# A change to a kernel

A Trainium2 kernel in Tile. Each change is traced through the code before it is run; then its result is given, and at the end why.

## The inputs

From the reference program:

~~~python
D_MODEL = 1024
BATCH = 1
SEQ = 1024
DEPTH = 1
DEC_BATCH = 1
DEC_SEQ = 32
PAST_LEN = 512
CHUNK = 64
N_META = 16
Q_BLOCK = 128
N_GROUPS = 4
GROUP_W = D_MODEL // N_GROUPS
HEAD_DIM = 64
N_HEADS = GROUP_W // HEAD_DIM
LRU_BLOCKS = 4
LRU_BW = GROUP_W // LRU_BLOCKS
LRU_C = 8.0
CONV_W = 4
D_FF = 2816
FFN_CONV = 3
ALPHA = (2.0 * DEPTH) ** 0.25
BETA_INIT = (8.0 * DEPTH) ** -0.25
LN_EPS = 1e-5
RMS_EPS = 1e-6
IN_SPLITS = (GROUP_W, GROUP_W,
             GROUP_W, GROUP_W, GROUP_W, N_HEADS,
             GROUP_W, GROUP_W, GROUP_W,
             GROUP_W, GROUP_W, GROUP_W, N_HEADS, N_HEADS, GROUP_W)
D_IN = 12 * GROUP_W + 3 * N_HEADS
STATE_NAMES = ('lru_conv', 'lru_h', 'fox_k', 'fox_v', 'fox_logf', 'sb_k', 'sb_v', 'dn_conv', 'dn_S', 'ffn_conv')
kernel_name = 'hybrid_streaming_encoder_step'
_first_inputs = setup_inputs
_narrow_inputs = setup_inputs
~~~

The reference program's inputs, by name, type and shape:

~~~text
x_prompt: float32 [1, 1024, 1024]
x_sample: float32 [1, 32, 1024]
state_lru_conv: float32 [1, 1, 3, 256]
state_lru_h: float32 [1, 1, 256]
cache_fox_k: float32 [1, 1, 512, 4, 64]
cache_fox_v: float32 [1, 1, 512, 4, 64]
cache_fox_logf: float32 [1, 1, 512, 4]
cache_sb_k: float32 [1, 1, 512, 4, 64]
cache_sb_v: float32 [1, 1, 512, 4, 64]
state_dn_conv: float32 [1, 1, 3, 768]
state_dn_S: float32 [1, 1, 4, 64, 64]
state_ffn_conv: float32 [1, 1, 2, 2816]
meta_tokens: float32 [16, 1024]
ln_in_g: float32 [1024]
ln_in_b: float32 [1024]
w_in: float32 [1, 1024, 3084]
b_in: float32 [1, 3084]
lru_conv_w: float32 [1, 4, 256]
lru_conv_b: float32 [1, 256]
lru_w_a: float32 [1, 4, 64, 64]
lru_b_a: float32 [1, 256]
lru_w_x: float32 [1, 4, 64, 64]
lru_b_x: float32 [1, 256]
lru_lambda: float32 [1, 256]
dn_conv_w: float32 [1, 4, 768]
dn_a_log: float32 [1, 4]
dn_dt_bias: float32 [1, 4]
dn_norm_g: float32 [1, 64]
grp_norm_g: float32 [1, 3, 256]
w_o: float32 [1, 1024, 1024]
ln1_g: float32 [1, 1024]
ln1_b: float32 [1, 1024]
ffn_w_in: float32 [1, 1024, 5632]
ffn_conv_w: float32 [1, 3, 2816]
ffn_conv_b: float32 [1, 2816]
ffn_w_out: float32 [1, 2816, 1024]
ln2_g: float32 [1, 1024]
ln2_b: float32 [1, 1024]
~~~

## The kernel

This version passes the check below. Parts that the changes do not touch are left out, as marked.

~~~python
import math
from contextlib import ExitStack, contextmanager
import concourse.bass as bass
import concourse.tile as tile
from concourse import mybir
F32 = mybir.dt.float32
F32R = mybir.dt.float32r
I32 = mybir.dt.int32
AF = mybir.ActivationFunctionType
OP = mybir.AluOpType
AX = mybir.AxisListType
P = 128
D = 1024
NS = 32
NM = 16
SEQ = 1024
T = NS + NM + SEQ
PAST = 512
NH = 4
HD = 64
DFF = 2816
NFT = DFF // P
ALPHA = 2.0 ** 0.25
LN_EPS = 1e-5
RMS_EPS = 1e-6
NEG = -1e30
UW = 1080
TB = [(0, 48)] + [(48 + 128 * i, 128) for i in range(8)]
CH = [(0, 304), (304, 384), (688, 384)]
CHTB = [(0, 1, 2), (3, 4, 5), (6, 7, 8)]
C_LRU_X, C_LRU_G = 0, 256
C_FQ, C_FK, C_FV, C_FF = 512, 768, 1024, 1280
C_SQ, C_SK, C_SV = 1284, 1540, 1796
C_DQ, C_DK, C_DV, C_DAB, C_DG = 2052, 2308, 2564, 2820, 2828
def AP(t, offset, ap):
    return bass.AP(tensor=t.tensor, offset=t.offset + offset, ap=ap)
class Gen:
    def __init__(self, tc, ins, outs, ctx):
        self.tc, self.nc, self.I, self.O, self.ctx = tc, tc.nc, ins, outs, ctx
        self.n = 0
        self.tab_users = []
# ... lines 42 to 66 stand in the diff
        return self.hp.tile([P, 384], dt, name=self.nm(name), tag="h1", bufs=NH1)[:, :w]
    def S1(self, name, n=256):
        return self.tp.tile([P, 256], F32, name=self.nm(name), tag="s1", bufs=NS1)[:, :n]
    def psum(self, single, pairs):
        if self.banks:
            self.banks.close()
        self.banks = ExitStack()
        self.pq = self.banks.enter_context(self.tc.tile_pool(name=self.nm("pq"), bufs=2, space=bass.MemoryType.PSUM))
        self.nps, self.npw = single, pairs
    def PS(self, name="ps"):
        return self.pq.tile([P, 512], F32, name=self.nm(name), tag="ps", bufs=self.nps)
    def PW(self, name="pw"):
        return self.pq.tile([P, 2, 512], F32, name=self.nm(name), tag="pw", bufs=self.npw)
    def MM(self, name="mm"):
        self.mmi = (self.mmi + 1) % 8
        if self.wide and self.mmi >= 2:
            return self.PS()
        return self.pp.tile([P, 512], F32, name=self.nm(name), tag="mm", bufs=2)
    def act(self, out, in_, f, bias=0.0, scale=1.0, **k):
        if f == AF.Copy:
            return self.nc.scalar.activation(out, in_, f, scale=scale, **k)
        r = self.nc.scalar.activation(out, in_, f, bias=bias, scale=scale, **k)
        if f in TABLES["all"]:
            assert f in TABLES[self.tab], (f, self.tab)
            self.order(r.ins, self.tab_load)
            self.tab_users.append(r.ins)
        return r
    @contextmanager
    def first(self):
        p = self.tc.cur_priority
        self.tc.cur_priority = p - 100000
        yield
        self.tc.cur_priority = p + (self.tc.cur_priority - (p - 100000))
    def order(self, later, earlier):
        self.tc.add_manual_dep(later, earlier.name,
                               mybir.DependencyInfo(mybir.DependencyClass.NoSync, mybir.DependencyReason.DATA),
                               reason="activation table")
    def table(self, name):
        ld = self.nc.scalar.preload_act_table_set(name).ins
        for u in self.tab_users:
            self.order(ld, u)
        self.tab, self.tab_load, self.tab_users = name, ld, []
    def tt(self, out, a, b, op, eng=None):
        return (eng or self.nc.vector).tensor_tensor(out, a, b, op)
    def ts(self, out, a, s1, s2, op0, op1=None, eng=None):
        eng = eng or self.nc.vector
        if op1 is None:
            return eng.tensor_scalar(out, a, s1, None, op0)
        return eng.tensor_scalar(out, a, s1, s2, op0, op1)
    def stt(self, out, a, s, b, op0, op1, eng=None):
        return (eng or self.nc.vector).scalar_tensor_tensor(out, a, s, b, op0, op1)
    def mm(self, out, l, r, start, stop):
        return self.nc.tensor.matmul(out, l, r, start=start, stop=stop)
    def tr(self, out, in_):
        n = in_.shape[0]
        return self.nc.tensor.transpose(out, in_, self.ident[:n, :n])
    def rsqrt(self, out, v, tmp, eng=None):
        self.act(tmp, v, AF.Ln)
# ... lines 125 to 138 left out
    def consts(self):
        nc, I = self.nc, self.I
# ... lines 141 to 177 left out
        def pack(rows, parts, extra=0):
            o, pos = 0, {}
            for i, (n_, off, k) in enumerate(parts):
# ... lines 181 to 186 left out
        ps = self.PS()
# ... lines 188 to 195 left out
        ps = self.PS()
# ... lines 197 to 201 left out
        ps = self.PS()
# ... lines 203 to 223 left out
        for i, c in enumerate((C_FQ, C_FQ + P, C_SQ, C_SQ + P)):
# ... lines 225 to 228 left out
    def ln_in(self):
        nc, I = self.nc, self.I
        self.hT = [[self.U("hh", F32R, T) for _ in range(8)], [self.U("hl", F32R, T) for _ in range(8)]]
        for ci, (c0, cw) in enumerate(CH):
            xs = []
            for tb in CHTB[ci]:
                n = TB[tb][1]
                x = self.U("x", F32, D)
                if tb == 0:
                    nc.sync.dma_start(x[:NS, :], AP(I["x_sample"], 0, [[D, NS], [1, D]]))
                    nc.sync.dma_start(x[NS:NS + NM, :], I["meta_tokens"])
                else:
                    nc.sync.dma_start(x, AP(I["x_prompt"], (tb - 1) * P * D, [[D, P], [1, D]]))
                self.normalise(x, n)
                xs.append((x, n))
            for f in range(8):
# ... lines 245 to 251 left out
                hi, lo = self.hT[0][f][:, c0:c0 + cw], self.hT[1][f][:, c0:c0 + cw]
                nc.vector.tensor_copy(hi, hs[:, :cw])
                self.tt(lo, hs[:, :cw], hi.bitcast(F32), OP.subtract, nc.gpsimd)
    def normalise(self, x, n):
        nc = self.nc
        st = self.S([P, 2, 6], "bst", 3)
        for i in range(2):
            nc.vector.bn_stats(st[:n, i, :], x[:n, 512 * i:512 * i + 512])
        mv = self.S([P, 4], "bmv", 3)
# ... lines 261 to 264 left out
    def split_w(self, src, ap, n, m):
        nc = self.nc
        w = n * m
        st = self.wp.tile([P, 512], F32, name=self.nm("wst"), tag="wst", bufs=NWS)[:, :w]
        hi = self.wp.tile([P, 512], F32R, name=self.nm("whi"), tag="whi", bufs=NWH)[:, :w]
        lo = self.wp.tile([P, 512], F32R, name=self.nm("wlo"), tag="wlo", bufs=NWH)[:, :w]
        nc.sync.dma_start(st.rearrange("p (k m) -> p k m", k=n), ap)
        self.act(hi, st, AF.Copy)
        self.tt(lo, st, hi.bitcast(F32), OP.subtract, nc.gpsimd)
        return hi, lo
    def load_w(self, src, ld, row, nk, col):
        H, L = [], []
        for k0 in range(0, nk, 4):
            n = min(4, nk - k0)
            hi, lo = self.split_w(src, AP(src, (row + P * k0) * ld + col, [[ld, P], [P * ld, n], [1, P]]), n, P)
            for i in range(n):
                H.append(hi[:, P * i:P * i + P])
                L.append(lo[:, P * i:P * i + P])
        return H, L
    def load_rows(self, src, row, nk, c0, w, ld=D):
        H, L = [], []
        g = 512 // w
        for k0 in range(0, nk, g):
            n = min(g, nk - k0)
            hi, lo = self.split_w(src, AP(src, (row + P * k0) * ld + c0, [[ld, P], [P * ld, n], [1, w]]), n, w)
            for i in range(n):
                H.append(hi[:, w * i:w * i + w])
                L.append(lo[:, w * i:w * i + w])
        return H, L
    def proj_units(self, c, evac):
        wh, wl = self.load_w(self.I["w_in"], 3084, 0, 8, c)
        for ci, (c0, cw) in enumerate(CH):
# ... lines 297 to 323 left out
    def proj_t_units(self, key):
        nc, I, O = self.nc, self.I, self.O
        pieces = {"s": ((C_SV, 256),), "f": ((C_FV, 256),), "g": ((C_DG, 256), (C_DAB, 8), (C_FF, 4))}[key]
        w = sum(x[1] for x in pieces)
        if key == "g":
            hi, lo = [], []
            for half in range(2):
                h = self.U("wvh", F32R, 4 * w).rearrange("p (k m) -> p k m", k=4)
                l = self.U("wvl", F32R, 4 * w).rearrange("p (k m) -> p k m", k=4)
                for k in range(4):
                    st = self.wp.tile([P, 512], F32, name=self.nm("wst"), tag="wst", bufs=NWS)[:, :w]
# ... lines 335 to 340 left out
                    hi.append(h[:, k])
                    lo.append(l[:, k])
        else:
            hi, lo = self.load_rows(I["w_in"], 0, 8, pieces[0][0], w, 3084)
# ... lines 345 to 355 left out
        for tb, (t0, n) in enumerate(TB):
            ps = self.MM()
            for k in range(8):
                xh, xl = self.hT[0][k][:, t0:t0 + n], self.hT[1][k][:, t0:t0 + n]
                wh, wl = hi[k], lo[k]
# ... lines 361 to 384 left out
    def evac_pad(self, dst, pad, ps, ci, c0, cw, bias=None, f=AF.Identity):
# ... lines 386 to 391 left out
    def store_states1(self):
        nc, O = self.nc, self.O
        ps = self.PS()
        self.tr(ps[:52, :P], self.st1)
        r = self.S([52, P], "strow", 1)
# ... lines 397 to 402 left out
    def store_states2(self):
        nc, O = self.nc, self.O
        ps = self.PS()
        self.tr(ps[:88, :P], self.st2)
        r = self.S([88, P], "strow", 1)
# ... lines 408 to 410 left out
    def lru_params(self):
# ... lines 412 to 438 left out
        for f in range(2):
            for i, nme in enumerate(("lru_w_a", "lru_w_x")):
# ... lines 441 to 478 left out
    def lru_scan(self):
# ... lines 480 to 483 left out
        for f, (xa, ti, tau, rr) in enumerate(st):
# ... lines 485 to 496 left out
    def lru_out(self):
        nc = self.nc
        hs, oa = self.lru_hs, []
        for f in range(2):
            g = self.U("lg", F32, T)
# ... lines 502 to 506 left out
            self.tt(g[:, NS:], g[:, NS:], h[:, NS + 3:T + 3], OP.mult)
            self.act(h[:, :T], g, AF.Square)
            oa.append(g)
        ps = self.PS()
        for tb, (t0, n) in enumerate(TB):
            for f in range(2):
                self.mm(ps[:n, tb:tb + 1], hs[f][:, t0:t0 + n], self.ones[:, 0:1], f == 0, f == 1)
# ... lines 514 to 525 left out
    def rms_done(self, v, r):
        tm = self.S([P, 9], "rmst", 2)
        self.ts(v, v, 1.0 / 256, RMS_EPS, OP.mult, OP.add)
        self.rsqrt_s(r, v, tm)
    def dn_gates(self):
# ... lines 531 to 535 left out
        x, e, g, eg, el, hb, be, hb2 = (t[:, i] for i in range(8))
# ... lines 537 to 553 left out
        ps = self.PS()
# ... lines 555 to 561 left out
        gi = self.S([P, 9, 4, 2], "dngi", 1)
# ... lines 563 to 566 left out
        ps = self.PS()
# ... lines 568 to 598 left out
    def cols(self, y, tb):
        if tb == 0:
            return [(y[:, 0:32], 0, 32), (y[:, 35:51], 32, 16)]
        t0 = TB[tb][0] + 3
        return [(y[:, t0:t0 + P], 0, P)]
    def dn_norms(self, ys):
        nc = self.nc
        ps = self.PS()
# ... lines 607 to 626 left out
    def dn_begin(self):
        nc = self.nc
        h4 = lambda s: s.rearrange("p (h d) -> p h d", h=4)
        t0 = self.U("dn0", F32, 1024)
        w0 = t0[:, 512:704].rearrange("p (i t) -> p i t", i=4)
        self.KT, self.VB, self.qgT, self.MA = [h4(t0[:, 0:256])], [h4(t0[:, 256:512])], [w0[:, 0:2]], [None]
# ... lines 633 to 635 left out
        self.xe0, self.A0 = h4(t0[:48, 704:896]), h4(t0[:64, 896:1024])
# ... lines 637 to 651 left out
    def dn_decay(self, tb, _):
        m, le = (self.m32, 32) if tb == 0 else (self.m64, 64)
        gm, dm = (self.S([P, 256], x, 2)[:, :4 * le].rearrange("p (h t) -> p h t", h=4) for x in ("gm", "dm"))
# ... lines 655 to 657 left out
    def dn_pre(self, tb, ys):
        nc = self.nc
        n = TB[tb][1]
# ... lines 661 to 682 left out
        wt = self.X("dw", F32, 768)
# ... lines 684 to 687 left out
        for i, (src, f) in enumerate(((kp, ri[:n, tb, 2]), (qp, ri[:n, tb, 0]), (qp, ri[:n, tb, 3]))):
# ... lines 689 to 695 left out
    def dn_turn(self, tb):
        n = TB[tb][1]
# ... lines 698 to 700 left out
        for i, a in enumerate((w[:, 0], w[:, 1], self.KT[tb][:n].rearrange("p h d -> p (h d)"), w[:, 2])):
# ... lines 702 to 734 left out
    def dn_substitute(self, mu, rows):
        nc = self.nc
        np_ = rows.stop - rows.start
        x = self.U("mx", F32, 1024)[rows]
# ... lines 739 to 749 left out
    def dn_wu(self, tb, e, r64):
        nc = self.nc
        n = TB[tb][1]
# ... lines 753 to 757 left out
        for i, x in enumerate((ke, vb)):
# ... lines 759 to 775 left out
        at = self.AT[tb]
        bs = wb.rearrange("p (c q) d -> p c q d", c=2)
        pw = [self.PS(), self.PS()]
        for c, (c0, cn) in enumerate(self.dn_chunks(tb)):
            r = slice(c0, c0 + cn)
            for i, x in enumerate((wb, vb)):
# ... lines 782 to 843 left out
    def dn_chain(self):
        nc, I = self.nc, self.I
# ... lines 846 to 849 left out
        S = ring[2]
        for e in range(2):
            nc.sync.dma_start(S[half[e], :, e, :], AP(I["state_dn_S"], 4096 * e, [[64, 64], [8192, 2], [1, 64]]))
        step, late = 0, None
        for tb, (t0, n) in enumerate(TB):
            po = self.PS()
            vb = self.VB[tb]
            for ic, (c0, cn) in enumerate(self.dn_chunks(tb)):
                r = slice(c0, c0 + cn)
                if tb == 0 and ic == 1:
                    self.dn_store(S, "s_dn_S")
                    S = None
                Sn = ring[step % 3]
                step += 1
                with self.first():
                    if S is not None:
                        pS = self.PS()[:, 0:P].rearrange("p (a d) -> p a d", a=2)
                        for h in range(4):
                            pr, e = divmod(h, 2)
                            self.mm(pS[half[e], pr, :], self.AT[tb][half[e], ic, pr, :], S[half[e], pr, e, :], True, True)
                    for e in range(2):
                        B = self.WB[tb][half[e], 2 * ic:2 * ic + 2]
                        if S is None:
# ... lines 873 to 876 left out
                if S is not None:
                    ws = self.PS()[:, 0:256]
                    for pr in range(2):
                        self.mm(ws[r, P * pr:P * pr + P], self.wT[tb][:, pr, r], S[:, pr], True, True)
# ... lines 881 to 883 left out
                for pr in range(2):
                    if S is not None:
                        self.mm(po[r, P * pr:P * pr + P], self.qgT[tb][:, pr, r], S[:, pr], True, False)
                    for e in range(2):
                        h = 2 * pr + e
                        a = self.A0[r, h, :cn] if tb == 0 else self.MA[tb][r, h, 1, :]
                        self.mm(po[r, 64 * h:64 * h + 64], a, vb[r, h, :], S is None, S is None or e == 1)
                S = Sn
# ... lines 892 to 895 left out
        self.dn_store(S, "p_dn_S")
    def dn_out(self, tb, po):
        nc = self.nc
        t0, n = TB[tb]
        gt = self.S([P, 256], "gt", 2)
        nc.sync.dma_start(gt[:n], self.vd["g"][tb, :n])
        h4 = lambda a: a.rearrange("p (h d) -> p h d", h=4)
        on = self.S1("on")[:n]
        self.act(on, po[:n, 0:256], AF.Square)
        rn = self.S([P, 12], "drn", 3)
        ss, ri, tm = rn[:n, 0:4], rn[:n, 4:8], rn[:n, 8:12]
        nc.vector.tensor_reduce(ss, h4(on), AX.X, OP.add)
# ... lines 908 to 916 left out
        nc.sync.dma_start(self.catd[:, :, t0:t0 + n].rearrange("a p t -> p a t"), c[:, :, :n])
    def dn_store(self, S, name):
        for e in range(2):
            self.nc.sync.dma_start(AP(self.O[name], 4096 * e, [[64, 64], [8192, 2], [1, 64]]),
                                   S[64 * e:64 * e + 64, :, e, :])
    def qk_units(self, key):
# ... lines 923 to 926 left out
        for pr in range(2):
            for isk in range(2):
                dr = self.dp.tile([2, P, T], F32R, name=f"scr{key}{pr}{isk}", tag=f"scr{key}{pr}{isk}")
# ... lines 930 to 933 left out
                def ev(ps, ci, c0, cw):
                    x = self.H("qx", 384)
                    hi = self.H("qhi", 384, F32R)
                    lo = self.H("qlo", 384, F32R)
                    self.act(x[:, :cw], ps[:, :cw], AF.Identity, bias=bias, scale=1.0 if isk else 0.125)
                    nc.vector.tensor_copy(hi[:, :cw], x[:, :cw])
                    self.tt(lo[:, :cw], x[:, :cw], hi[:, :cw].bitcast(F32), OP.subtract, nc.gpsimd)
                    for i, t in ((0, hi), (1, lo)):
# ... lines 942 to 950 left out
                    for i, tb in enumerate(tbs):
                        n = TB[tb][1]
# ... lines 953 to 965 left out
    def fox_logf(self):
        nc, I, O = self.nc, self.I, self.O
        f = self.ex[:, :, 8:12]
        t = self.S([P, 9, 4], "flt", 2)
        e = self.S([P, 9, 4], "fle", 2)
# ... lines 971 to 976 left out
        lf = self.S([P, 9, 4], "flt", 2)
# ... lines 978 to 983 left out
        nf = self.U("nf")
        ps0 = self.PS()
        self.tr(ps0[:4, 0:48], nl[0:48, 0, :])
        nc.vector.tensor_tensor_scan(nf[:4, 32:48], one(16), ps0[:4, 32:48], 0.0, OP.mult, OP.add)
        prev = nf[:4, 47:48]
        sm = self.S([4, 32], "fsm", 1)
        nc.vector.tensor_copy(sm, ps0[:4, 0:32])
        for g in range(2):
# ... lines 992 to 995 left out
            nc.vector.tensor_tensor_scan(nf[:4, o:o + 512], one(512), ps[:4, :], prev, OP.mult, OP.add)
            prev = nf[:4, o + 511:o + 512]
        self.nfd = self.dp.tile([4, T], F32, name="nfd", tag="nfd")
        nc.sync.dma_start(self.nfd[:, 32:T], nf[:4, 32:T])
        pf = self.S([P, 4, 4], "pf", 1)
# ... lines 1001 to 1024 left out
    def load_v(self, key):
        nc = self.nc
        vw = 65 if key == "f" else 64
        v0 = self.U("v0", F32, 776)
        vs, vm = (v0[:r, 260 * i:260 * i + 260].rearrange("p (h d) -> p h d", h=4)[:, :, :vw] for i, r in ((0, 32), (1, 16)))
        vt = [self.U("v" + key, F32, 4 * 4 * vw).rearrange("p (b h d) -> p b h d", b=4, h=4) for _ in range(2)]
# ... lines 1031 to 1040 left out
    def stacked(self, key, h):
# ... lines 1042 to 1044 left out
        q = self.U("qst", F32R, T)
        kh = self.U("kst", F32R, T)
        kl = self.U("klt", F32R, T)
        dq, dk = self.qk[key, pr, 0], self.qk[key, pr, 1]
        b = lambda a: a.bitcast(F32)
        for half in range(2):
            o = slice(64 * half, 64 * half + 64)
            nc.sync.dma_start(b(q[o, 32:T]), b(dq[half, r, 32:T]))
            nc.sync.dma_start(b(kh[o, 32:T]), b(dk[0, r, 32:T]))
            nc.sync.dma_start(b(kl[o, 32:T]), b(dk[1, r, 32:T]))
# ... lines 1055 to 1057 left out
        return [(a, b, 32 if a == 0 else 48 + P * (a - 1), 48 + P * b) for a, b in runs]
    def scores(self, st, key, n, j, b, k0, k1):
        q, kh, kl = st
        z = self.PW().rearrange("p b c -> p (b c)")
        q0 = 32 if j == 0 else TB[j][0]
        w = k1 - k0
        m = self.mneg_r if key == "f" else self.mnegs_r
        for s in range(0, w, 512):
            e = min(s + 512, w)
            d0, d1 = max(s, q0 - k0), min(e, q0 - k0 + n)
            diag = b == j and d0 < d1
            self.mm(z[:n, s:e], q[:, q0:q0 + n], kh[:, k0 + s:k0 + e], True, False)
            self.mm(z[:n, s:e], q[:, q0:q0 + n], kl[:, k0 + s:k0 + e], False, not diag)
            if diag:
                self.mm(z[:n, d0:d1], self.identr[:n, :n], m[:n, d0 - (q0 - k0):d1 - (q0 - k0)], False, True)
        return z[:n, :w]
    def attn_row(self, key, h, j, blocks, n, V, ot):
        nc = self.nc
        vw = 65 if key == "f" else 64
        vs, vm, vt, _ = V
        x = self.PS()
        o = x[32:48, 256:256 + vw] if j == 0 else x[:, 256:256 + vw]
        self.tr(x[:16, 0:n], blocks[0])
        t0 = self.S([16, P], "pt0", 2)
        nc.vector.tensor_copy(t0[:, :n], x[:16, :n])
        pt = self.X("pt", F32, 1024).rearrange("p (b n) -> p b n", b=8) if j else None
        for a in range(1, j + 1, 4):
            g = min(4, j + 1 - a)
            ps = self.MM()
            for i in range(g):
                self.tr(ps[:, P * i:P * i + P], blocks[a + i])
            dst, src = pt[:, a - 1:a - 1 + g, :], ps[:, :P * g].rearrange("p (g n) -> p g n", n=P)
            if key == "f" and a == 1:
                self.act(dst, src, AF.Copy)
            else:
                nc.vector.tensor_copy(dst, src)
        self.mm(o, t0[:, :n], vm[:, h, :], True, j == 0)
        for kb in range(1, j + 1):
            self.mm(o, pt[:, kb - 1, :], vt[(kb - 1) // 4][:, (kb - 1) % 4, h, :], False, kb == j)
        dst = ot[j][32:48 if j == 0 else P, 64 * h:64 * h + 64] if j == 0 else ot[j][:, 64 * h:64 * h + 64]
        if key == "f":
            rc = self.S([P, 1], "rc", 2)
            rc = rc[32:48] if j == 0 else rc
            nc.vector.reciprocal(rc, o[:, 64:65])
            self.ts(dst, o[:, 0:64], rc, None, OP.mult)
        else:
            nc.vector.tensor_copy(dst, o)
    def attention(self):
        runs = [(key, h, j, c) for key in "sf" for h in range(4) for j in ROWS for c in reversed(self.attn_chunks(j))]
        half = len(runs) // 2
        heads = [i for i, (_, _, j, c) in enumerate(runs) if j == ROWS[0]]
        V, ot, st, rows = {}, {}, {}, {}
        stages = {"f": [self.fox_max, self.fox_exp], "s": [self.sb_log, self.sb_sum]}
        def open_(key):
            V[key] = v = self.load_v(key)
            ot[key] = [v[3]] + [u[:, b] for u in (self.U("ot", F32, 1024).rearrange("p (b d) -> p b d", b=4)
                                                  for _ in range(2)) for b in range(4)]
        def stack(i):
# ... lines 1116 to 1122 stand in the diff
        stack(0)
        self.load_h()
        self.sample_attn("s", V["s"][0], ot["s"][0])
        fill = self.w_o_units("d", None)
        late = []
        for t in range(len(runs) + 7):
            if t == half - 8:
                open_("f")
            if t == half + 3:
                self.sample_attn("f", V["f"][0], ot["f"][0])
            if t + AHEAD in heads:
                stack(t + AHEAD)
            for s in (0, 1, 3):
                if not 0 <= t - s < len(runs):
                    continue
                key, h, j, c = runs[t - s]
                d = rows.setdefault((key, h, j), {})
                if not d:
                    d.update(st=st[key, h][0], nf=st[key, h][1], j=j, n=16 if j == 0 else P, blocks={}, carry=0.0)
                if s < 2:
                    stages[key][s](d, *c)
                    for _ in range(s + (t % 4 == 0 and key == "f") * s):
                        next(fill, None)
                elif c[0] == 0:
                    del rows[key, h, j]
                    self.attn_row(key, h, j, d["blocks"], d["n"], V[key], ot[key])
                    if (key, h, j) == ("s", 3, ROWS[-1]):
                        for _ in fill:
                            pass
                        fill = self.w_o_units("s", ot["s"])
                    if (key, h) == ("f", 3):
                        if j == ROWS[0]:
                            for _ in fill:
                                pass
                            last = self.w_o_units("f", ot["f"])
                        late.append((t + 1, j))
            while late and late[0][0] <= t:
                j = late.pop(0)[1]
                for _ in range(4):
                    next(last, None)
                i = ROWS.index(j)
                if i:
                    self.ln1_rows(ROWS[i - 1])
        for _ in last:
            pass
        self.ln1_rows(ROWS[-1])
    def row_blocks(self, a, b, p):
        out, o = {}, 0
        for kb in range(a, b + 1):
            w = 16 if kb == 0 else P
            out[kb] = p[:, o:o + w]
            o += w
        return out
# ... lines 1176 to 1182 stand in the diff
        nc.vector.tensor_tensor_reduce(s[:n, k0 - 32:k1 - 32], z, d["nf"][:n, k0:k1], 1.0, 2 * NEG, OP.add, OP.max,
                                       mx[:n, i:i + 1])
        if a == 0:
            nc.vector.tensor_reduce(mx[:n, 2:3], mx[:n, 0:i + 1], AX.X, OP.max, negate=True)
    def fox_exp(self, d, a, b, k0, k1):
        if a:
            return
        n, j = d["n"], d["j"]
        p = d["s"][:n, 0:16 + P * j]
        self.act(p, p, AF.Exp, bias=d["mx"][:n, 2:3])
        d["blocks"] = self.row_blocks(0, j, p)
    def softplus_log(self, z, e):
        self.ts(e, z, 40.0, None, OP.min)
        self.act(e, e, AF.Exp)
        self.act(e, e, AF.Ln, bias=1.0)
    def sb_probs(self, z, e, n, w, carry):
        self.tt(e, z, e, OP.max)
        self.nc.vector.tensor_tensor_scan(e[:, ::-1], self.ones[:n, 0:1].to_broadcast([n, w]), e[:, ::-1], carry,
                                          OP.mult, OP.add)
        c = self.S([P, 1], "sbc", 4)[:n]
        self.ts(c, e[:, 0:1], 1.0, None, OP.mult)
        self.tt(e, z, e, OP.subtract, self.nc.gpsimd)
        self.act(e, e, AF.Exp)
        return c
# ... lines 1207 to 1213 stand in the diff
    def sb_sum(self, d, a, b, k0, k1):
        z, e = d[a]
        d["carry"] = self.sb_probs(z, e, d["n"], k1 - k0, d["carry"])
        d["blocks"].update(self.row_blocks(a, b, e))
    def sample_attn(self, key, vs, o0):
# ... lines 1219 to 1232 stand in the diff
                self.tr(ps[:, P * b:P * b + P], kc[:, b, P * pr:P * pr + P])
            nc.scalar.copy(kT[:, pr, :], ps)
        z = self.PW().rearrange("p b c -> p (b c)")
        sm = self.qS[key]
        for h in range(4):
            pr, h2 = divmod(h, 2)
            r = slice(64 * h2, 64 * h2 + 64)
            o = slice(32 * h, 32 * h + 32)
            self.mm(z[o, 0:512], sm[r, 0, pr, :], kT[r, pr, :], True, key == "s")
            self.mm(z[o, 512:544], sm[r, 0, pr, :], sm[r, 1, pr, :], True, False)
        if key == "f":
            self.mm(z[:, 0:512], self.selh, self.nfs[:, 0:512], False, True)
            self.mm(z[:, 512:544], self.selh, self.nfs[:, 512:544], False, False)
# ... lines 1246 to 1257 stand in the diff
        ps = self.PS()
        for b in range(4):
            self.tr(ps[:, P * b:P * b + P], p[:, P * b:P * b + P])
        pt = self.X("pt", F32, 512).rearrange("p (b n) -> p b n", b=4)
        nc.scalar.copy(pt, ps.rearrange("p (b n) -> p b n", b=4))
        x = self.PS()
        self.tr(x[:32, :P], p[:, 512:544])
        pn = self.S([32, P], "pn", 1)
        nc.vector.tensor_copy(pn, x[:32, :P])
        po = self.PS()
        for h in range(4):
            o = po[0:32, vw * h:vw * h + vw]
            for b in range(4):
                self.mm(o, pt[:, b, 32 * h:32 * h + 32], vc[:, b, h, :], b == 0, False)
            self.mm(o, pn[:, 32 * h:32 * h + 32], vs[:, h, :], False, True)
        src = po[0:32, 0:4 * vw].rearrange("p (h d) -> p h d", h=4)
        dst = o0[0:32, :].rearrange("p (h d) -> p h d", h=4)
        if key == "f":
            rc = self.S([32, 4], "rcs", 1)
            nc.vector.reciprocal(rc[:, :, None], src[:, :, 64:65])
            self.tt(dst, src[:, :, 0:64], rc[:, :, None].to_broadcast([32, 4, 64]), OP.mult)
        else:
            nc.vector.tensor_copy(dst, src)
    def residual(self):
        nc = self.nc
        self.hd = self.dp.tile([9, P, D], F32, name="hd", tag="hd")
        w = self.w_o_weights("a")
        x = []
        for g in self.lru_o:
            hi, lo = self.U("ahi", F32R, T), self.U("alo", F32R, T)
            self.act(hi, g, AF.Copy, scale=1.0)
            self.tt(lo, g, hi.bitcast(F32), OP.subtract, nc.gpsimd)
            x.append((hi, lo))
        for tb, (t0, n) in enumerate(TB):
            hs = self.U("hres", F32, D)[:n]
            xt = [[a[i][:, t0:t0 + n] for a in x] for i in range(2)]
            for half in range(2):
                h = hs[:, 512 * half:512 * half + 512]
                ps = self.MM()
                for i in range(4):
                    for j in range(2):
                        self.mm(ps[:n, P * i:P * i + P], self.hT[j][4 * half + i][:, t0:t0 + n], self.identr, j == 0, j == 1)
                self.act(h, ps[:n], AF.Copy, scale=ALPHA)
                ps = self.w_o_product(xt, w[half], n)
                self.stt(h, ps[:n], self.rms_r[0][:n, tb:tb + 1], h, OP.mult, OP.add)
# ... lines 1303 to 1310 stand in the diff
    def cat_rows(self, mixer, tb, ot=None):
        t0, n = TB[tb]
        x, hi, lo = (self.H(nme, 256, dt).rearrange("p (a t) -> p a t", a=2)[:, :, :n]
                     for nme, dt in (("cx", F32), ("chi", F32R), ("clo", F32R)))
        if ot is None:
            self.nc.sync.dma_start(x, self.catd[:, :, t0:t0 + n].rearrange("a p t -> p a t"))
        else:
            i = {"f": 1, "s": 2}[mixer]
            ps = self.PS()
            for pr in range(2):
                self.tr(ps[:, P * pr:P * pr + n], ot[tb][:n, P * pr:P * pr + P])
                self.act(x[:, pr], ps[:, P * pr:P * pr + n], AF.Copy, scale=self.grp_g[:, 2 * i + pr:2 * i + pr + 1])
        self.act(hi, x, AF.Copy)
        self.tt(lo, x, hi.bitcast(F32), OP.subtract, self.nc.gpsimd)
        return [[a[:, k] for k in range(2)] for a in (hi, lo)]
    def w_o_part(self, ps, x, w, n, k):
        a, b = x[0][k], x[1][k]
        self.mm(ps[:n], a, w[0][k], k == 0, False)
        self.mm(ps[:n], b, w[0][k], False, False)
        self.mm(ps[:n], a, w[1][k], False, k == 1)
    def w_o_product(self, x, w, n):
        ps = self.MM()
        for k in range(2):
            self.w_o_part(ps, x, w, n, k)
        return ps
    def w_o_units(self, mixer, ot):
        i = {"d": None, "f": 1, "s": 2}[mixer]
        w = self.w_o_weights(mixer)
        if ot is not None:
# ... lines 1340 to 1346 stand in the diff
                sq = self.S1("aosq")[:n]
                c = slice(tb, tb + 1)
                self.act(sq, ot[tb][:n], AF.Square, accum_out=v[:n, c])
                self.ts(v[:n, c], v[:n, c], 1.0 / 256, RMS_EPS, OP.mult, OP.add)
                self.rsqrt(r[:n, c], v[:n, c], tm[:n, c])
            nx = self.cat_rows(mixer, ROWS[o + 1], ot) if o < 8 and mixer != "f" else None
            for half in range(2):
                ps = self.MM()
                for k in range(2):
                    self.w_o_part(ps, x, w[half], n, k)
                    if half + k < 2:
                        yield
                h = self.h[tb][:n, 512 * half:512 * half + 512]
                if ot is None:
                    self.tt(h, h, ps[:n], OP.add)
                else:
                    self.stt(h, ps[:n], r[:n, c], h, OP.mult, OP.add)
            x = nx
            yield
    def gain_tiles(self, name):
        out = []
        for c in "gb":
            t = self.U("gain", F32, D)
            self.nc.scalar.dma_start(t, AP(self.I[f"{name}_{c}"], 0, [[0, P], [1, D]]))
            out.append(t)
        return out
    def layer_norm(self, x, n, gains):
        self.normalise(x, n)
        self.tt(x[:n], x[:n], gains[0][:n], OP.mult)
        self.tt(x[:n], x[:n], gains[1][:n], OP.add, self.nc.gpsimd)
    def ln1_rows(self, tb):
        nc = self.nc
        x, n = self.h[tb], TB[tb][1]
        st = self.S([P, 2, 6], "bst", 3)
        for i in range(2):
            nc.vector.bn_stats(st[:n, i, :], x[:n, 512 * i:512 * i + 512])
        mv = self.S([P, 5], "bmv", 3)
        mu, v, r, tm, b = (mv[:n, i:i + 1] for i in range(5))
        nc.vector.bn_aggr(mv[:n, 0:2], st[:n])
        self.ts(v, v, LN_EPS, None, OP.add)
        self.rsqrt(r, v, tm)
        self.stt(b, mu, -1.0, r, OP.mult, OP.mult)
        self.act(x[:n], x[:n], AF.Identity, bias=b, scale=r)
    def ln1(self):
        nc = self.nc
        self.x1 = [[self.U("xh", F32R, T) for _ in range(8)], [self.U("xl", F32R, T) for _ in range(8)]]
        for ci, (c0, cw) in enumerate(CH):
            for f in range(8):
                ps = self.PS()
                o = 0
                for tb in CHTB[ci]:
                    n = TB[tb][1]
                    self.tr(ps[:, o:o + n], self.h[tb][:n, P * f:P * f + P])
                    o += n
                hs = self.H("hs", cw)
                self.act(hs, ps[:, :cw], AF.Identity, bias=self.ln1_c[:, 8 + f:9 + f], scale=self.ln1_c[:, f:f + 1])
                hi, lo = self.x1[0][f][:, c0:c0 + cw], self.x1[1][f][:, c0:c0 + cw]
                nc.vector.tensor_copy(hi, hs)
                self.tt(lo, hs, hi.bitcast(F32), OP.subtract, nc.gpsimd if f % 3 == 2 else nc.vector)
    def ln1_gains(self):
        gains = self.gain_tiles("ln1")
        for tb, (_, n) in enumerate(TB):
            h = self.h[tb][:n]
            self.tt(h, h, gains[0][:n], OP.mult)
            self.tt(h, h, gains[1][:n], OP.add, self.nc.gpsimd)
    def ffn_tile(self, f):
        nc, I = self.nc, self.I
        L = 1074
        xp = self.X("fx")
        nc.gpsimd.tensor_copy(xp[:, 0:2], self.ffn_state[:, f:44:22])
        nc.gpsimd.memset(xp[:, 34:36], 0.0)
        whi, wlo = self.load_w(I["ffn_w_in"], 2 * DFF, 0, 8, P * f)
        for ci, (c0, cw) in enumerate(CH):
            ps = self.MM()
            self.dense_chunk(ps, whi, wlo, self.x1[0], self.x1[1], c0, cw)
            self.evac_pad(xp, 2, ps, ci, c0, cw)
        nc.gpsimd.tensor_copy(self.st2[:, f:44:22], xp[:, 32:34])
        nc.gpsimd.tensor_copy(self.st2[:, 44 + f:88:22], xp[:, 1074:1076])
        y = self.X("fy")
        w = lambda i: self.ffn_w[:, 22 * i + f:22 * i + f + 1]
        self.ts(y[:, :L], xp[:, 0:L], w(0), self.ffn_b[:, f:f + 1], OP.mult, OP.add)
        self.stt(y[:, :L], xp[:, 1:1 + L], w(1), y[:, :L], OP.mult, OP.add)
        self.stt(y[:, :L], xp[:, 2:2 + L], w(2), y[:, :L], OP.mult, OP.add)
# ... lines 1430 to 1436 stand in the diff
            a = y[:, c0:c0 + cw]
            if ci == 0:
                self.tt(a[:, 0:NS], g[:, 0:NS], ps[:, 0:NS], OP.mult)
                self.tt(a[:, NS:cw], g[:, NS + 2:cw + 2], ps[:, NS:cw], OP.mult)
            else:
                self.tt(a, g[:, c0 + 2:c0 + cw + 2], ps[:, :cw], OP.mult)
            self.act(hi[:, c0:c0 + cw], a, AF.Copy)
            self.tt(lo[:, c0:c0 + cw], a, hi[:, c0:c0 + cw].bitcast(F32), OP.subtract, nc.gpsimd)
        return hi, lo
    def ffn_acc(self, tb, c0, wh, wl, acts, first):
        t0, n = TB[tb]
        m = len(acts)
        ps = self.MM()[:n, :256]
        for k, (xh, xl) in enumerate(acts):
            a, b = xh[:, t0:t0 + n], xl[:, t0:t0 + n]
            self.mm(ps, a, wh[k], k == 0, False)
            self.mm(ps, b, wh[k], False, False)
            self.mm(ps, a, wl[k], False, k == m - 1)
        h = self.h[tb][:n, c0:c0 + 256]
        if first:
            self.stt(h, h, ALPHA, ps, OP.mult, OP.add)
        else:
            self.tt(h, h, ps, OP.add)
    def ffn_out(self, f0, acts, first):
        for c0 in range(0, D, 256):
            wh, wl = self.load_rows(self.I["ffn_w_out"], P * f0, len(acts), c0, 256)
            for tb in range(9):
                self.ffn_acc(tb, c0, wh, wl, acts, first)
    def ffn_last(self, f0, acts):
        quarters = range(0, D, 256)
        w = [self.load_rows(self.I["ffn_w_out"], P * f0, len(acts), c0, 256) for c0 in quarters]
        self.store_states2()
        gains = self.gain_tiles("ln2")
        for tb in range(9):
            for c0 in quarters:
                self.ffn_acc(tb, c0, *w[c0 // 256], acts, False)
            self.ln2(tb, gains)
    def ffn(self):
        f = 0
        for g, n in enumerate(FFN_GROUPS):
            acts = []
            f0 = f
            for i in range(n):
                acts.append(self.ffn_tile(f))
                f += 1
            if f < NFT:
                self.ffn_out(f0, acts, g == 0)
            else:
                self.ffn_last(f0, acts)
    def ln2(self, tb, gains):
        nc, O = self.nc, self.O
        y = self.h[tb]
        self.layer_norm(y, TB[tb][1], gains)
        if tb == 0:
            nc.sync.dma_start(AP(O["y_sample"], 0, [[D, NS], [1, D]]), y[:NS])
        else:
            nc.sync.dma_start(AP(O["y_prompt"], (tb - 1) * P * D, [[D, P], [1, D]]), y)
    def build(self):
        self.catd = self.dp.tile([2, P, T], F32, name="catd", tag="catd")
        self.vd, self.qk, self.qS, self.rms_r = {}, {}, {}, {}
        self.st1, self.st2 = self.C([P, 52], "st1"), self.C([P, 88], "st2")
        self.table(T_EXP)
        self.consts()
        self.lru_params()
        self.table(T_GELU)
        self.ln_in()
        self.lru()
        self.proj_t("g")
        self.table(T_SQRT)
        self.lru_scan()
        self.table(T_EXP)
        self.dn_gates()
        self.table(T_GELU)
        self.lru_out()
        self.residual()
        ys = [[self.dn_conv(2 * i + pr) for pr in range(2)] for i in range(3)]
        self.store_states1()
        self.wide = False
        self.filler = self.fillers()
        self.table(T_EXP)
        self.attn_consts()
        self.dn_norms(ys)
        self.dn_begin()
        self.dn_blockwise(ys)
        self.dn_solve()
# ... lines 1522 to 1529 stand in the diff
        self.ln1()
        self.table(T_GELU)
# ... lines 1532 to 1540 stand in the diff
          "sqrt_and_others": (AF.Sqrt,), "all": (AF.Exp, AF.Ln, AF.Tanh, AF.Gelu_apprx_tanh, AF.Sqrt)}
T_EXP, T_GELU, T_SQRT = "natural_log_exp_and_others", "gelu_apprx_tanh_and_others", "sqrt_and_others"
_INS = ['x_prompt', 'x_sample', 'state_lru_conv', 'state_lru_h', 'cache_fox_k', 'cache_fox_v', 'cache_fox_logf',
        'cache_sb_k', 'cache_sb_v', 'state_dn_conv', 'state_dn_S', 'state_ffn_conv', 'meta_tokens', 'ln_in_g', 'ln_in_b',
        'w_in', 'b_in', 'lru_conv_w', 'lru_conv_b', 'lru_w_a', 'lru_b_a', 'lru_w_x', 'lru_b_x', 'lru_lambda', 'dn_conv_w',
        'dn_a_log', 'dn_dt_bias', 'dn_norm_g', 'grp_norm_g', 'w_o', 'ln1_g', 'ln1_b', 'ffn_w_in', 'ffn_conv_w',
        'ffn_conv_b', 'ffn_w_out', 'ln2_g', 'ln2_b']
def _state(pre, L):
    return [(pre + "lru_conv", (1, 1, 3, 256)), (pre + "lru_h", (1, 1, 256)), (pre + "fox_k", (1, 1, L, 4, 64)),
            (pre + "fox_v", (1, 1, L, 4, 64)), (pre + "fox_logf", (1, 1, L, 4)), (pre + "sb_k", (1, 1, L, 4, 64)),
            (pre + "sb_v", (1, 1, L, 4, 64)), (pre + "dn_conv", (1, 1, 3, 768)), (pre + "dn_S", (1, 1, 4, 64, 64)),
            (pre + "ffn_conv", (1, 1, 2, 2816))]
_OUTS = [("y_prompt", (1, 1024, 1024)), ("y_sample", (1, 32, 1024))] + _state("p_", 1040) + _state("s_", 32)
def kernel(**inputs):
    import numpy as np
    import concourse.bacc as bacc
    from concourse.bass_utils import run_bass_kernel_spmd
    nc = bacc.Bacc("TRN2", target_bir_lowering=False, num_devices=1)
    arrays, ins, outs = {}, {}, {}
    for name in _INS:
        a = np.ascontiguousarray(inputs[name])
        arrays["in_" + name] = a
        ins[name] = nc.dram_tensor("in_" + name, a.shape, mybir.dt.from_np(a.dtype), kind="ExternalInput").ap()
    for name, shape in _OUTS:
        outs[name] = nc.dram_tensor("out_" + name, shape, F32, kind="ExternalOutput").ap()
    with tile.TileContext(nc) as tc:
        with ExitStack() as ctx:
            Gen(tc, ins, outs, ctx).build()
    r = run_bass_kernel_spmd(nc, [arrays], core_ids=[0])
    return tuple(r.results[0]["out_" + name] for name, _ in _OUTS)
~~~

## The check

Each version is built for the chip and then run in the instruction-level simulator with its race detector on. The run must end, and the outputs must be finite and agree with the reference within bounds. A version can fail by a data race, a semaphore race, a deadlock, NaN or inf, wrong values, a read of memory that it has not written, or a refusal by the build. The simulator fills memory that was never written with NaN and refuses most reads of bytes that still belong to an earlier tile. Tile gives a tile its slot at its first write; tiles of one tag take their slots in the order in which the code first writes them, while other ready work may be reordered; a deadlock over slots is found when the kernel is built. The race detector takes semaphore waits and drains, with what follows from them, as order. Queue order serves between TensorE's matmuls and transposes, except in the row-tile case below; on another engine it does not order a compute instruction's write after an earlier compute instruction's read, whatever the distance. It also counts as data races, when nothing orders them, two engines on one PSUM bank and 32-partition quadrant, reads included; two matmuls from different row tiles of one tiling mode into one bank and quadrant; and two Pool instructions in which different Q7 cores both read or both write the same 16 partitions, the cores being counted from each operand's start partition. A wait on an engine's compute instruction covers its earlier compute instructions. Most reads of SBUF or PSUM bytes last written under another tensor's name are refused, padding included.

## Change 1, to the kernel above

~~~diff
--- before.py
+++ after.py
@@ -42,25 +42,33 @@
         self.mmi, self.wide = 0, True
         tp = lambda name, bufs, **k: ctx.enter_context(tc.tile_pool(name=name, bufs=bufs, **k))
         self.cp = tp("cp", 1)
-        self.up = tp("up", NU)
         self.wp = tp("wp", 2)
         self.tp = tp("tp", 2)
         self.hp = tp("hp", 1)
         self.pp = tp("pp", 2, space=bass.MemoryType.PSUM)
-        self.banks, self.pq = None, None
+        self.banks, self.ups = None, None
         self.psum(6, 0)
+        self.slots(NU)
         self.dp = tp("dp", 1, space=bass.MemoryType.DRAM)
     def nm(self, s):
         self.n += 1
         return f"{s}_{self.n}"
     def C(self, shape, name, dt=F32):
         return self.cp.tile(shape, dt, name=name, tag=name)
-    def U(self, name="u", dt=F32, w=UW):
-        t = self.up.tile([P, UW], dt, name=self.nm(name), tag="U")
+    def slots(self, U, E=0, X=0):
+        if self.ups:
+            self.ups.close()
+        self.ups = ExitStack()
+        self.up = self.ups.enter_context(self.tc.tile_pool(name=self.nm("up"), bufs=2))
+        self.nu = {"U": U, "E": E, "X": X}
+    def U(self, name="u", dt=F32, w=UW, tag="U"):
+        tag = tag if self.nu[tag] else "U"
+        t = self.up.tile([P, UW], dt, name=self.nm(name), tag=tag, bufs=self.nu[tag])
         return t if w == UW else t[:, :w]
-    def X(self, name="x", dt=F32, w=UW):
-        t = self.up.tile([P, UW], dt, name=self.nm(name), tag="X", bufs=2)
-        return t if w == UW else t[:, :w]
+    def E(self, *a):
+        return self.U(*a, tag="E") if len(a) == 3 else self.U(a[0], F32, UW, "E")
+    def X(self, *a):
+        return self.U(*a, tag="X") if len(a) == 3 else self.U(a[0], F32, UW, "X")
     def S(self, shape, tag, bufs=2, dt=F32):
         return self.tp.tile(shape, dt, name=self.nm(tag), tag=tag, bufs=bufs)
     def H(self, name, w=384, dt=F32):
@@ -1116,7 +1124,7 @@
             key, h = runs[i][:2]
             nf = None
             if key == "f":
-                nf = self.U("nfb", F32, T)
+                nf = self.E("nfb", F32, T)
                 self.nc.scalar.dma_start(nf[:, 32:T], AP(self.nfd, h * T + 32, [[0, P], [1, T - 32]]))
             st[key, h] = self.stacked(key, h), nf
         open_("s")
@@ -1176,7 +1184,7 @@
     def fox_max(self, d, a, b, k0, k1):
         nc, n, j = self.nc, d["n"], d["j"]
         if b == j:
-            d["s"], d["mx"] = self.U("s", F32, T), self.S([P, 3], "mx", 4)
+            d["s"], d["mx"] = self.E("s", F32, T), self.S([P, 3], "mx", 4)
         s, mx = d["s"], d["mx"]
         z = self.scores(d["st"], "f", n, j, b, k0, k1)
         i = 0 if b == j else 1
@@ -1207,7 +1215,7 @@
     def sb_log(self, d, a, b, k0, k1):
         p = self.scores(d["st"], "s", d["n"], d["j"], b, k0, k1)
         n, w = d["n"], k1 - k0
-        z, e = self.U("sbz", F32, w)[:n], self.U("sbe", F32, w)[:n]
+        z, e = self.E("sbz", F32, w)[:n], self.E("sbe", F32, w)[:n]
         self.act(z, p, AF.Copy)
         self.softplus_log(z, e)
         d[a] = z, e
@@ -1219,14 +1227,14 @@
         nc, I = self.nc, self.I
         kn, vn = ("cache_fox_k", "cache_fox_v") if key == "f" else ("cache_sb_k", "cache_sb_v")
         vw = 65 if key == "f" else 64
-        kc = self.U("kc", F32, 1024).rearrange("p (b d) -> p b d", b=4)
+        kc = self.E("kc", F32, 1024).rearrange("p (b d) -> p b d", b=4)
         nc.scalar.dma_start(kc, I[kn].rearrange("a b (n p) h d -> p (a b n) (h d)", p=P))
-        vc = self.U("vc", F32, 16 * vw).rearrange("p (b h d) -> p b h d", b=4, h=4)
+        vc = self.E("vc", F32, 16 * vw).rearrange("p (b h d) -> p b h d", b=4, h=4)
         if key == "f":
             nc.gpsimd.memset(vc[:, :, :, 64:65], 1.0)
         for b in range(4):
             nc.scalar.dma_start(vc[:, b, :, 0:64], I[vn].rearrange("a b (n p) h d -> (a b n) p h d", p=P)[b])
-        kT = self.U("kTp", F32, 1024).rearrange("p (a k) -> p a k", a=2)
+        kT = self.E("kTp", F32, 1024).rearrange("p (a k) -> p a k", a=2)
         for pr in range(2):
             ps = self.PS()
             for b in range(4):
@@ -1246,12 +1254,12 @@
         self.mm(z[:, 512:544], self.ident, self.msk[key], False, True)
         z = z[:, 0:544]
         if key == "f":
-            p = self.U("psm", F32, 544)
+            p = self.E("psm", F32, 544)
             mx = self.S([P, 3], "mx", 4)
             nc.vector.tensor_reduce(mx[:, 0:1], z, AX.X, OP.max, negate=True)
             self.act(p, z, AF.Exp, bias=mx[:, 0:1])
         else:
-            zs, p = self.U("sbz", F32, 544), self.U("sbe", F32, 544)
+            zs, p = self.E("sbz", F32, 544), self.E("sbe", F32, 544)
             self.act(zs, z, AF.Copy)
             self.softplus_log(zs, p)
             self.sb_probs(zs, p, P, 544, 0.0)
@@ -1303,8 +1311,6 @@
             nc.sync.dma_start(self.hd[tb, :n], hs)
     def load_h(self):
         self.h = [self.U("h", F32, D) for _ in range(9)]
-        for tb, (t0, n) in enumerate(TB):
-            self.nc.scalar.dma_start(self.h[tb][:n], self.hd[tb, :n])
     def w_o_weights(self, mixer):
         k0 = {"a": 0, "f": 2, "s": 4, "d": 6}[mixer]
         return [self.load_rows(self.I["w_o"], P * k0, 2, 512 * half, 512) for half in range(2)]
@@ -1340,7 +1346,13 @@
             v, r = self.rms(i)
             tm = self.C([P, 9], f"rmst{i}")
         x = None
+        if mixer == "d":
+            for tb in ROWS[:2]:
+                self.nc.scalar.dma_start(self.h[tb][:TB[tb][1]], self.hd[tb, :TB[tb][1]])
         for o, tb in enumerate(ROWS):
+            if mixer == "d" and o < 7:
+                hn = ROWS[o + 2]
+                self.nc.scalar.dma_start(self.h[hn][:TB[hn][1]], self.hd[hn, :TB[hn][1]])
             n = TB[tb][1]
             x = x or self.cat_rows(mixer, tb, ot)
             if ot is not None:
@@ -1430,7 +1442,7 @@
         self.act(xp[:, :L], y[:, :L], AF.Gelu_apprx_tanh)
         g = xp
         whi, wlo = self.load_w(I["ffn_w_in"], 2 * DFF, 0, 8, DFF + P * f)
-        hi, lo = self.U("ah", F32R, T), self.U("al", F32R, T)
+        hi, lo = self.E("ah", F32R, T), self.E("al", F32R, T)
         for ci, (c0, cw) in enumerate(CH):
             ps = self.MM()
             self.dense_chunk(ps, whi, wlo, self.x1[0], self.x1[1], c0, cw)
@@ -1522,8 +1534,9 @@
         self.dn_solve0()
         self.dn_chain()
         self.fill(1000)
+        self.psum(2, 2)
+        self.slots(25, 8, 2)
         self.fox_logf()
-        self.psum(2, 2)
         self.attention()
         self.wide = True
         self.psum(6, 0)
@@ -1532,9 +1545,10 @@
         self.ln1_gains()
         self.ffn()
         self.banks.close()
+        self.ups.close()
 AHEAD = 5
 ROWS = [0, 8, 1, 7, 2, 6, 3, 5, 4]
-NU, NH1, NS1, NWS, NWH = 33, 6, 3, 3, 4
+NU, NH1, NS1, NWS, NWH = 35, 6, 3, 3, 4
 LP = 1075
 FFN_GROUPS = [4, 4, 4, 4, 4, 2]
 TABLES = {"natural_log_exp_and_others": (AF.Exp, AF.Ln), "gelu_apprx_tanh_and_others": (AF.Tanh, AF.Gelu_apprx_tanh),
~~~

### Trace

1. Hunks, in diff order.
 - Constructor: pool `up` is no longer opened first. `slots(NU)` opens it last among the SBUF pools, with `dp` (DRAM) after it. `slots(U, E=0, X=0)` closes the old pool and opens a new one. `U`, `E` and `X` choose tags "U", "E" and "X", and a tag with count 0 falls back to "U".
 - `stack`: `nfb` moves to `E`.
 - `fox_max`: `s` moves to `E`.
 - `sb_log`: `sbz` and `sbe` move to `E`.
 - `sample_attn`: `kc`, `vc`, `kTp`, `psm`, `sbz` and `sbe` move to `E`.
 - `load_h`: only names nine tiles; the DMAs go into `w_o_units("d")`, two rows ahead.
 - `ffn_tile`: `ah` and `al` move to `E`.
 - `build`: `psum(2, 2)` now precedes `fox_logf`, and `slots(25, 8, 2)` comes between them.
 - End: `self.ups.close()`, and NU becomes 35.

2. Space. Before: 33 U slots plus 2 X slots, 35 of 1080*4 = 4320 bytes. After the constructor: 35 slots under tag U. After the switch: 25 + 8 + 2 = 35. There is no growth, so no total is needed.

3. Arguments. `self.X("fx")` has one argument and gives `U("fx", F32, UW, "X")`. `self.X("pt", F32, 1024)` has three and gives `U("pt", F32, 1024, tag="X")`. `E("nfb", F32, T)` and `E("ah", F32R, T)` take the same path. `nu` always has all three keys. The calls are sound.

4. First phase: does sending X tiles to tag U starve it? The old code held at most 33 U and 2 X tiles in slots at once, and it built. Their sum, 35, is the new count. The merged tag likely does not starve.

5. Pool swap: can a tile of the old `up` be read after `slots(25, 8, 2)`? `self.hT` serves `residual` and the fillers, and `fill(1000)` precedes the swap. `dn_chain` also ends before it. `fox_logf` reads `self.ex`, whose creation is in left-out lines; its pool cannot be told. `vd`, `qk`, `nfd`, `catd` and `hd` are not named by the swap, and those whose creation is printed come from `dp`.

6. `psum(2, 2)` before `fox_logf`: that function calls `PS()`, now with two buffers. `ps0` is last seen read at `tensor_copy(sm, ps0[:4, 0:32])`, before the `for g in range(2)` loop. In the printed part one `ps` is in use at a time. Lines 1001 to 1024 are left out. Banks: mm 2 + ps 2 + pw 2*2 = 8, the full PSUM.

7. Attention, tag U with 25 slots. `open_("s")` takes `v0`, two `vt` and two `ot`: 5. `load_h` gives 9, as they get written. `stacked` takes `qst`, `kst` and `klt`, and with AHEAD = 5 two heads overlap: 6. `open_("f")` at `t == half - 8` adds 5 while the "s" set is still live. The sum is 9 + 5 + 5 + 6 = 25. `nf` in `fox_logf` has no printed reader during these later steps. By the printed calls this fits.

8. Attention, tag E with 8. `fox_max` holds one `s` per row and a row stays live for about three turns; `nfb` takes one per head, two at the overlap. `sb_log` takes two per chunk, and `sb_sum` leaves the `sbe` tile live in `blocks` until `attn_row`. `sample_attn` takes kc, vc, kTp and then psm, or sbz with sbe, with `kc` finished after its transposes. For "f" that is `vc`, `kTp` and `psm` beside about three rows and `nfb`. `attn_chunks` is left out, so an exact peak for the "s" part cannot be formed; no overflow shows in the printed lines.

9. Row loads of `h`. On the first `next(fill)`, rows `ROWS[:2]` = 0 and 8 are loaded; at o = 0 row 1, at o = 3 `ROWS[5]` = 6, at o = 6 `ROWS[8]` = 4. `o < 7` ends there, so all nine are covered before `self.tt(h, h, ps[:n], OP.add)` of the same row. The slice `[:TB[tb][1]]` writes just the rows that are read. Generator "d" is drained at ("s", 3, last row) before `w_o_units("s")` touches `h`. This is sound.

10. After attention: the tail of `build` is fully printed and includes `self.ln1()`, `self.table(T_GELU)`, `self.ln1_gains()`, `self.ffn()`. No further `slots` call stands there, so tag U keeps 25. `ln1` does `self.x1 = [[self.U("xh", F32R, T) for _ in range(8)], [self.U("xl", F32R, T) for _ in range(8)]]`: 16 tiles. `self.h` holds 9. Together 25 live, with every V, ot and stack tile gone.

11. Who asks for U next? `ln1_gains` calls `gain_tiles("ln1")`, whose line is `t = self.U("gain", F32, D)`, twice. No hunk moves it to `E`. The demand is 27 against 25. The passing code had 33, so 8 slots were free here and were later used by `ah` and `al` (16 + 9 + 8 = 33).

12. Can one of the 25 be released before the gains are written? `x1` tiles are read by `dense_chunk(..., self.x1[0], self.x1[1], ...)` in every `ffn_tile`, f = 0 to 21. `h` tiles live until `ln2`. Suppose the scheduler runs ahead with FFN tiles 0 to 3: their `ah` and `al` take all 8 E slots. Tile 4 needs an E slot, released only after `ffn_out` group 0 has read its activations. Its `ffn_acc` needs PSUM evacuated by `self.stt(h, h, ALPHA, ps, ...)`, which must follow the `ln1_gains` multiply and add on the same `h`. Those need the gain tiles, which need a U slot from `x1`, which needs FFN tile 21. The cycle is closed: gain write → x1 release → tile 21 → E release → group 0 accumulate on h → gain multiply → gain write. Reordering ready work does not open it.

13. Could the gain DMA be first written before `x1` is filled? Tiles of tag U are first written in code order, and all 16 `x1` tiles come before the gains. The early `h` tiles cannot go either, for `ln1_gains` itself reads them.

14. Weighing. Loads of `h`, spaces and arguments hold. The E peak in attention and the pool of `ex` are uncertain, but the shortage at `ln1_gains` is certain on every schedule: 25 slots filled by `x1` and `h`, two more wanted. A slot deadlock is found when the kernel is built, so the forecast is a deadlock at the build, before any simulation.

Verdict before the run: it deadlocks (chance of passing: 3 in 100).

### Result

The version deadlocked.

~~~text
DeadlockException: Deadlock detected!
Tile gain_1819_9838 (needed by I-9839, InstDMACopy from kernel.py::1382) is waiting for a slot of tag 'U' of pool 'up_830' (bufs=25); all of that tag's slots are held by h_850_5938, h_851_5939, h_852_5940, h_853_5941, h_854_5942, h_855_5943, h_856_5944, h_857_5945, h_858_5946, xh_1755_9629, xh_1756_9630, xh_1757_9631, xh_1758_9632, xh_1759_9633, xh_1760_9634, xh_1761_9635, xh_1762_9636, xl_1763_9637, xl_1764_9638, xl_1765_9639, xl_1766_9640, xl_1767_9641, xl_1768_9642, xl_1769_9643, xl_1770_9644.
Tile whi_1940_10937 (needed by I-10940, InstActivation from kernel.py::95) is waiting for a slot of tag 'whi' of pool 'wp' (bufs=4); all of that tag's slots are held by whi_1910_10661, whi_1913_10667, whi_1925_10799, whi_1928_10805.
Tile wst_1957_11080 (needed by I-11083, InstDMACopy from kernel.py::279) is waiting for a slot of tag 'wst' of pool 'wp' (bufs=3); all of that tag's slots are held by wst_1939_10936, wst_1942_10942, wst_1954_11074.
Tile mm_1923_10784 (needed by I-10785, InstMatmult from kernel.py::127) is waiting for a slot of tag 'mm' of pool 'pp' (bufs=2); all of that tag's slots are held by mm_1915_10672, mm_1916_10686.
Tile ps_1931_10824 (needed by I-10825, InstMatmult from kernel.py::127) is waiting for a slot of tag 'ps' of pool 'pq_1754' (bufs=6); all of that tag's slots are held by ps_1917_10700, ps_1918_10714, ps_1919_10728, ps_1920_10742, ps_1921_10756, ps_1922_10770.
If the tiles on a line above must be live at the same time, raise bufs= for their tag or give some of them another tag.
  line 1580, in kernel: with tile.TileContext(nc) as tc:
~~~

## Trying a fix

Steps 10 to 12 found this fault. The message's 25 holders of tag U are nine `h`, eight `xh` and eight `xl`; `gain_1819_9838` is the 26th. The gains need slots outside U: E's eight are free of attention tiles by then.

~~~diff
--- before.py
+++ after.py
@@ -1379,5 +1379,5 @@
         out = []
         for c in "gb":
-            t = self.U("gain", F32, D)
+            t = self.E("gain", F32, D)
             self.nc.scalar.dma_start(t, AP(self.I[f"{name}_{c}"], 0, [[0, P], [1, D]]))
             out.append(t)
~~~

Both `ln1` gains are first written before any `ah` or `al`, and they leave E once `ln1_gains` has read them, so the cycle opens. The last FFN group holds four E tiles, and the `ln2` gains make six of eight. U stays at 25 and the space is unchanged. The risk left is a race or a stale read around the pool swap, which the deadlock would have hidden; it weighs moderately. Chance of passing: 86 in 100.

The patched version passed the check.

The run confirms that the build ends and the outputs agree; the patched version was not run on a chip. The patch cures the fault and keeps the whole change. It gives up two `E` slots until `ln1_gains` ends, so beside the gains `ah` and `al` of three FFN tiles fit, not four. The one line also moves the `ln2` gains, and no run tested that apart. The try's "The gains need slots outside U" is too strong: `self.slots(27, 8, 2)` would also give them slots, if space allows; no run tried it.

## Why change 1 failed

A tile is written only once its tag has a free slot, and a slot is freed only by the last use of the tile in it; a cycle between the two stops the build. The rule comes from the check's terms and the message. Before the change `U` had 33 slots: the gains fitted beside the 25, and nothing held them beyond `ln1_gains`, so the last `ah` and `al` tiles could take their slots.

On a chip. The build stops while the instructions are being ordered, so no program exists and nothing reaches a chip.

The trace in hindsight. The forecast was right, by the right cause. Steps 10 and 11 decided it. One detail of step 1 is false: pool `up` was not opened first before, for `self.cp = tp("cp", 1)` stood ahead of it; nothing in the forecast rests on that. Step 12's cycle through tile 4 is one possible order of the jam; the message shows the gain wait and the PSUM and weight tags full, but names no E tile, so that part is not confirmed. Step 5 left a doubt over the pool of `ex`, step 6 over lines 1001 to 1024, and step 8 over `attn_chunks`. The patched version differs from the failing one only in the gain tag, so its pass settles them: the pool of `ex`, the 25 and 8 slots in attention, and the `psum(2, 2)` move all hold for the check.

To carry over. When a shared slot tag is split or its count cut, recount the tiles live in every phase that runs on the new counts, including short-lived ones such as gain tiles whose calls the diff leaves on the old tag.
